# A change to a kernel

A Trainium2 kernel in Tile for eight cores. Each change is traced through the code before it is run; then its result is given, and at the end why.

## The inputs

From the reference program:

~~~python
D_MODEL = 1024
BATCH = 1
SEQ = 256
DEPTH = 2
N_HEADS = 16
HEAD_DIM = D_MODEL // N_HEADS
D_FF = 4 * D_MODEL
N_MIXERS = 2
N_A_LAYERS = (DEPTH + 1) // 2
N_B_LAYERS = DEPTH // 2
NUM_BUCKETS = 32
MAX_DISTANCE = 128
MOBA_BLOCK = 256
MOBA_TOPK = 3
MOBA_Q_CHUNK = 64
DSA_Q_LORA = 256
DSA_KV_LORA = 256
IDX_HEADS = 8
IDX_DIM = 64
DSA_TOPK_MAX = 256
DSA_Q_CHUNK = 128
DSA_IN_DIM = DSA_Q_LORA + DSA_KV_LORA + IDX_DIM + IDX_HEADS
EPS = 1e-6
NEG = -1e30
kernel_name = "hybrid_moba_dsa_decoder"
_drawn_inputs = setup_float32
def setup_float32(seed: int = 0) -> dict:
    key = jax.random.key(0)
    ks = jax.random.split(key, 20)
    D, H, Dh = D_MODEL, N_HEADS, HEAD_DIM
    nrm = lambda k, shape, s: jax.random.normal(k, shape, jnp.float32) * s
    gain = lambda k, shape: 1.0 + 0.05 * jax.random.normal(k, shape, jnp.float32)
    return {
        "x": nrm(ks[0], (BATCH, SEQ, D), 1.0),
        "rel_bias": nrm(ks[1], (NUM_BUCKETS, H), 0.2),
        "ln_attn": gain(ks[2], (DEPTH, D)),
        "ln_mlp": gain(ks[3], (DEPTH, D)),
        "moba_w_qkv": nrm(ks[4], (N_A_LAYERS, D, 3 * D), D ** -0.5),
        "moba_w_o": nrm(ks[5], (N_A_LAYERS, D, D), D ** -0.5),
        "dsa_w_in": nrm(ks[6], (N_B_LAYERS, D, DSA_IN_DIM), D ** -0.5),
        "dsa_g_q": gain(ks[7], (N_B_LAYERS, DSA_Q_LORA)),
        "dsa_g_kv": gain(ks[8], (N_B_LAYERS, DSA_KV_LORA)),
        "dsa_w_uq": nrm(ks[9], (N_B_LAYERS, DSA_Q_LORA, H * Dh), DSA_Q_LORA ** -0.5),
        "dsa_w_qi": nrm(ks[10], (N_B_LAYERS, DSA_Q_LORA, IDX_HEADS * IDX_DIM), DSA_Q_LORA ** -0.5),
        "dsa_w_uk": nrm(ks[11], (N_B_LAYERS, H, Dh, DSA_KV_LORA), DSA_KV_LORA ** -0.5),
        "dsa_w_uv": nrm(ks[12], (N_B_LAYERS, H, DSA_KV_LORA, Dh), DSA_KV_LORA ** -0.5),
        "dsa_w_o": nrm(ks[13], (N_B_LAYERS, H * Dh, D), (H * Dh) ** -0.5),
        "mlp_w_up": nrm(ks[14], (DEPTH, D, D_FF), D ** -0.5),
        "mlp_w_down": nrm(ks[15], (DEPTH, D_FF, D), 0.5 * D_FF ** -0.5),
        "final_norm": gain(ks[16], (D,)),
    }
def setup_float32(seed=0):
    import zlib
    import numpy as np
    out = dict(_drawn_inputs(seed))
    spreads = {}
    factors = {'dsa_g_kv': 3.604}
    for name, (base, spread) in spreads.items():
        noise = np.random.default_rng([zlib.crc32(name.encode()), seed]).standard_normal(out[name].shape)
        drawn = base * np.exp(spread * noise) if base else spread * noise
        out[name] = __import__('jax').numpy.asarray(drawn.astype(out[name].dtype))
    for name, factor in factors.items():
        out[name] = (out[name] * factor).astype(out[name].dtype)
    return out
def setup_inputs():
    return {k: jnp.asarray(v).astype(jnp.bfloat16) for k, v in setup_float32(0).items()}
~~~

## The kernel

This version passes the check below. Parts that the changes do not touch are left out, as marked.

~~~python
import math
import ml_dtypes
import numpy as np
import concourse.bass as bass
from concourse import mybir
BF = mybir.dt.bfloat16
F32 = mybir.dt.float32
A = mybir.AluOpType
AF = mybir.ActivationFunctionType
AX = mybir.AxisListType.X
ALL8 = ("core_a", "core_b", "hbm")
G = [list(range(8))]
NEG = -1e30
EPS = 1e-6
def input_shard_spec():
    return {
        "moba_w_o": (None, None, ALL8),
        "mlp_w_up": (None, None, ALL8),
        "mlp_w_down": (None, ALL8, None),
    }
def _consts():
    eye = np.eye(128, dtype=np.float32)
    j128 = eye[::-1]
    j1 = np.zeros((128, 128), np.float32)
    for half in range(2):
        for h in range(4):
            for i in range(16):
                j1[half * 64 + h * 16 + i, h * 32 + half * 16 + 15 - i] = -1
    rep = np.zeros((128, 128), np.float32)
    rep[:] = np.tile(np.eye(32, dtype=np.float32), (4, 4))
    blk = np.zeros((128, 64), np.float32)
    blk[:64] = np.kron(np.eye(16, dtype=np.float32), np.ones((4, 4), np.float32))
    sel = np.zeros((128, 4, 64), np.float32)
    for c in range(4):
        for r in range(8):
            for i in range(16):
                sel[r * 16 + i, c, i * 4 + c] = 1
    sel = sel.reshape(128, 256)
    d = 255 - np.arange(512)
    n = np.maximum(d, 0)
    nf = np.maximum(n, 1).astype(np.float32)
    large = 16 + (np.log(nf / np.float32(16)) / np.float32(math.log(8)) * np.float32(16)).astype(np.int32)
    b = np.where(n < 16, n, np.minimum(large, 31))
    oh = np.zeros((33, 512), np.float32)
    oh[:32] = (np.arange(32)[:, None] == b[None]) & (d >= 0)[None]
    oh[32] = np.where(d < 0, np.float32(NEG), 0)
    eyes = np.concatenate([eye, j128], 1).astype(ml_dtypes.bfloat16)
    pack = np.concatenate([j1, rep, blk, sel], 1).astype(ml_dtypes.bfloat16)
    caus = np.where(np.arange(256)[:, None] >= np.arange(256)[None], 0, NEG).astype(ml_dtypes.bfloat16)
    return eyes, pack, oh.astype(ml_dtypes.bfloat16), caus
def kernel(tc, ins, outs):
    nc = tc.nc
    E = mybir.EngineType
    with tc.manual_schedule(engines={E.PE, E.Activation, E.DVE}):
        _kernel(tc, nc, ins, outs[0])
def _kernel(tc, nc, ins, out):
    x = ins["x"]
    eyes_np, pack_np, oh_np, caus_np = _consts()
    eyes_d = nc.inline_tensor(eyes_np, name="consteyes")
    pack_d = nc.inline_tensor(pack_np, name="constpack")
    oh_d = nc.inline_tensor(oh_np, name="constbucket")
    caus_d = nc.inline_tensor(caus_np, name="constcausal")
    tdram = nc.dram_tensor("bias_scratch", [16, 512], BF)
    mm = nc.tensor.matmul
    V, S, PL = nc.vector, nc.scalar, nc.gpsimd
    H2 = range(2)
    with tc.sbuf_pool(name="sb", bufs=1) as pool, tc.sbuf_pool(name="wk", bufs=2) as wk, \
            tc.psum_pool(name="ps", bufs=7) as pp:
        def ps(shape=(128, 512), dt=F32):
            return pp.tile(list(shape), dt, name="ps", tag="ps")
        def T(shape, dt, name, tag=None):
            return pool.tile(list(shape), dt, name=name, tag=tag or name)
        def W(shape, dt, name, bufs=2):
            return wk.tile(list(shape), dt, name=name, tag=name, bufs=bufs)
        def after(load, gate):
            tc.add_manual_dep(
                load.ins, gate.ins.name,
                mybir.DependencyInfo(mybir.DependencyClass.Sync, mybir.DependencyReason.DATA), reason="load order")
        def in_turn(later, earlier):
            tc.add_manual_dep(
                later.ins, earlier.ins.name,
                mybir.DependencyInfo(mybir.DependencyClass.NoSync, mybir.DependencyReason.DATA), reason="Pool order")
        def sync_load(o, i, gate=None):
            d_ = nc.sync.dma_start(out=o, in_=i)
            if gate is not None:
                after(d_, gate)
            return d_
        warm = T([128, 2], F32, "warm")
        V.memset(warm[:], 0.0)
# ... lines 90 to 95 left out
        nc.scalar.dma_start(out=eyes[:], in_=eyes_d[:])
        ident, j128 = eyes[:, 0:128], eyes[:, 128:256]
        gl = T([42, 128], BF, "gl")
        nc.scalar.dma_start(out=gl[0:16], in_=ins["ln_attn"][:, :].rearrange("l (k p) -> (l k) p", p=128))
        rb = T([33, 16], BF, "rb")
        nc.scalar.dma_start(out=rb[0:32], in_=ins["rel_bias"][:, :])
        oh = T([33, 512], BF, "oh")
        nc.scalar.dma_start(out=oh[:], in_=oh_d[:])
        wqkv = [T([128, 8, 128], BF, f"wqkv{b}") for b in range(3)]
        def load_qkv(b, gate=None):
            sync_load(wqkv[b][:], ins["moba_w_qkv"][0][:, bass.ds(pid * 128 + b * 1024, 128)]
                      .rearrange("(k p) c -> p k c", p=128), gate)
        load_qkv(0)
        load_qkv(1)
        sync_load(xt[1][:], x[0, 128:256, :])
        zb = T([128, 512], BF, "zb")
        V.memset(zb[:], 0.0)
        V.memset(rb[32:33], 1.0)
        pdum = pp.tile([128, 512], F32, name="pdum", tag="pdum", bufs=1)
        def keep_warm(n):
            for _ in range(n):
                mm(pdum[:], zb[:, 0:128], zb[:], start=True, stop=True)
        onesf = T([128, 128], F32, "onesf")
        V.memset(onesf[:], 1.0)
        mhalf = T([128, 2], F32, "mhalf")
        V.memset(mhalf[:], -0.5)
        epst = T([128, 1], F32, "epst")
        V.memset(epst[:], EPS)
        identf = T([128, 128], F32, "identf")
        V.tensor_copy(identf[:], ident)
        def rsqrt(dst, src):
            n, w = src.shape
            PL.tensor_tensor(dst, src, mhalf[0:n, 0:w], op=A.pow)
        rs = T([128, 2], F32, "rs")
        ss = T([128, 4], F32, "ss")
        pgl, ptb = ps([128, 42], BF), ps([2, 384])
        xp = [[ps([128, 8 // n, 128], BF) for _ in range(n)] for n in (4, 4)]
        gT = T([128, 42], F32, "gT")
        def transpose_x(t, ks=range(8)):
            for k in ks:
                nc.tensor.transpose(xp[t][k % len(xp[t])][:, k // len(xp[t])], xt[t][:, k * 128:(k + 1) * 128], ident)
        def square_x(t):
            junk = W([128, 1024], BF, "junk", 1)
            S.activation(junk[:, 0:512], xt[t][:, 0:512], AF.Square, scale=1.0 / 32, accum_out=ss[:, t:t + 1])
            V.tensor_tensor_reduce(out=junk[:, 512:1024], in0=xt[t][:, 512:1024], in1=xt[t][:, 512:1024],
                                   scale=1.0 / 1024, scalar=EPS, op0=A.mult, op1=A.add, accum_out=ss[:, 2 + t:3 + t])
        def mean_x(t):
            PL.tensor_tensor(ss[:, 2 + t:3 + t], ss[:, 2 + t:3 + t], ss[:, t:t + 1], op=A.add)
            rsqrt(rs[:, t:t + 1], ss[:, 2 + t:3 + t])
        xT = [[(T([128, 128], BF, f"xh{t}{k}"), T([128, 128], BF, f"xl{t}{k}")) for k in range(8)] for t in H2]
        def split_hi(t, k):
            S.activation(xT[t][k][0][:], xp[t][k % len(xp[t])][:, k // len(xp[t])], AF.Copy, scale=gT[:, k:k + 1])
        def split_lo(t, k):
            V.scalar_tensor_tensor(xT[t][k][1][:], xp[t][k % len(xp[t])][:, k // len(xp[t])], gT[:, k:k + 1], xT[t][k][0][:],
                                   op0=A.mult, op1=A.subtract)
        QT, KT, Vv = [None] * 2, [None] * 2, [None] * 2
        rbc, rd = [None] * 2, [None] * 2
        def row_scale_v(t):
            rd[t] = W([128, 128], F32, "rd")
            V.tensor_scalar(rd[t][:], identf[:], rs[:, t:t + 1], None, op0=A.mult)
        prow = [None] * 2
        def row_scale_mm(t):
            mm(prow[t][:], onesf[:], rd[t][:], start=True, stop=True)
        def row_scale_copy(t):
            rbc[t] = T([128, 128], F32, f"rbc{t}")
            S.copy(rbc[t][:], prow[t][:])
        def project(b, t, p=None, ks=range(8)):
            p = p or ps([128, 128])
            for k in ks:
                for e in H2:
                    if b < 2:
                        mm(p[:], wqkv[b][:, k], xT[t][k][e][:], start=k + e == 0, stop=k + e == 8)
                    else:
                        mm(p[:], xT[t][k][e][:], wqkv[2][:, k], start=k + e == 0, stop=k + e == 8)
            return p
        def finish(b, t, p):
            v = T([128, 128], F32, f"qkv{b}{t}")
            if b == 0:
                V.scalar_tensor_tensor(v[:], p[:], 0.125, rbc[t][:], op0=A.mult, op1=A.mult)
                QT[t] = v
            elif b == 1:
                V.tensor_tensor(v[:], p[:], rbc[t][:], op=A.mult)
                KT[t] = v
            else:
                S.activation(v[:], p[:], AF.Copy, scale=rs[:, t:t + 1])
                Vv[t] = v
        strip = T([128, 2, 256], BF, "strip")
        def scores(t):
            nk = 128 * (t + 1)
            r = []
            for h in H2:
                hs = slice(h * 64, h * 64 + 64)
                p = ps([128, 256])
                for kt in range(t + 1):
                    mm(p[:, kt * 128:(kt + 1) * 128], QT[t][hs], KT[kt][hs], start=kt == 0, stop=False,
                       skip_group_check=True)
                r.append(p)
            for h in H2:
                last = mm(r[h][:, :nk], j128, strip[:, h, 256 - nk:256], start=False, stop=True, skip_group_check=True)
            return r, last
        nms = [T([128, 8], F32, f"nm{t}") for t in H2]
        Ps = [[T([128, 256], F32, f"P{t}{h}") for h in H2] for t in H2]
        PTs = [T([128, 2, 2, 128], F32, f"PT{t}", tag=f"pr{t}") for t in H2]
        def sm_max(t, h, pS):
            nk = 128 * (t + 1)
            V.reduce_max(nms[t][:, h:h + 1], pS[h][:, :nk], axis=AX, negate=True)
        def sm_exp(t, h, pS):
            nk = 128 * (t + 1)
            S.activation(Ps[t][h][:, :nk], pS[h][:, :nk], AF.Exp, bias=nms[t][:, h:h + 1],
                         accum_out=nms[t][:, 2 + h:3 + h])
        def sm_norm(t, h):
            nk = 128 * (t + 1)
            V.reciprocal(nms[t][:, 4 + h:5 + h], nms[t][:, 2 + h:3 + h])
            V.tensor_scalar(Ps[t][h][:, :nk], Ps[t][h][:, :nk], nms[t][:, 4 + h:5 + h], None, op0=A.mult)
        def transpose_p(t):
            for h in H2:
                p = ps([128, 2, 128])
                for kt in range(t + 1):
                    nc.tensor.transpose(p[:, kt], Ps[t][h][:, kt * 128:(kt + 1) * 128], identf[:])
                if h ^ t:
                    S.copy(PTs[t][:, h, :t + 1], p[:, :t + 1])
                else:
                    V.tensor_copy(PTs[t][:, h, :t + 1], p[:, :t + 1])
# ... lines 219 to 266 left out
        def load_up(l, gate):
            for k in range(4):
                sync_load(wup[l][:, 2 * k:2 * k + 2], ins["mlp_w_up"][l][256 * k:256 * (k + 1), :]
                          .rearrange("(k p) c -> p k c", p=128), gate)
        def load_down(l, gate, js=range(4)):
            for j in js:
                sync_load(wdn[l][:, j], ins["mlp_w_down"][l][128 * j:128 * (j + 1), :], gate)
# ... lines 274 to 334 left out
        def split_x(src, gcol, i, t):
            xs = T([128, 2, 128], BF, f"xs{i}{t}")
            S.activation(xs[:, 0], src, AF.Copy, scale=gcol)
            xlast[0] = V.scalar_tensor_tensor(xs[:, 1], src, gcol, xs[:, 0], op0=A.mult, op1=A.subtract)
            return xs
        def gather_x(xs, i, t):
            xa = T([128, 8, 2, 128], BF, f"xa{i}{t}")
            with tc.collective(replica_groups=G, shared_outs=[xa[:]], sems=1, stream=f"half{t}") as cc:
                inc = cc.remote_dma_broadcast_einops(xa[:], xs[:], remote_sem=cc.sems[0], repeat="R p e f -> S p R e f")
                cc.wait_inc(cc.sems[0], inc, acquire=[xa[:]])
            return xa
        def square_T(xT_):
            sq = W([128, 128], F32, "sq")
            S.activation(sq[:] if len(xT_.shape) == 2 else sq[:].rearrange("p (u f) -> p u f", u=2), xT_, AF.Square)
            return sq
# ... lines 350 to 363 left out
        def give_x(xT_, t):
            xw = T([128, 8, 16], F32, f"xw{t}")
            with tc.collective(replica_groups=G, shared_outs=[xw[:]], sems=1, stream=f"give{t}") as cc:
                inc = cc.remote_dma_broadcast_einops(xw[:], xT_.rearrange("p (s t) -> p s t", s=8),
                                                     remote_sem=cc.sems[0], rearrange="R p S t -> S p R t")
                in_turn(cc.last_trigger, sent[-1])
                sent.append(cc.last_trigger)
                cc.wait_inc(cc.sems[0], inc, acquire=[xw[:]])
            return xw
        x1a, s81 = [None] * 2, [None] * 2
        pa = [T([128, 2, 9, 64], F32, f"pa{t}") for t in H2]
        def out_proj(t):
            p = ps([128, 128])
            mm(p[:], xo[:, t], ident, start=True, stop=False)
            for k in range(8):
                for e in H2:
                    mm(p[:], wo1[:, k], oTa[t][:, k, e], start=False, stop=k + e == 8)
            xs = split_x(p[:], gown[:, 0:1], 0, t)
            V.tensor_copy(pa[t][:, :, 8], p[:].rearrange("p (u f) -> p u f", u=2))
            x1a[t] = gather_x(xs, 0, t)
# ... lines 384 to 397 left out
        def up0(t, j2, between=None):
            p = ps([128, 2, 128])
            for j in H2:
                if j and between is not None:
                    between()
                for k in range(8):
                    for e in H2:
                        c0 = (2 * j2 + j) * 128
                        last = mm(p[:, j], wup[0][:, k, c0:c0 + 128], x1a[t][:, k, e],
                                  start=k + e == 0, stop=k + e == 8)
            js = slice(2 * j2, 2 * j2 + 2)
            hh = hT[t]
            r = W([128, 2, 128], F32, "r")
            S.activation(r[:], p[:], AF.Relu)
            S.activation(hh[:, js, 0], r[:], AF.Square)
            r2 = W([128, 2, 128], F32, "r2")
            V.tensor_tensor(r2[:], r[:], r[:], op=A.mult)
            V.tensor_tensor(hh[:, js, 1], r2[:], hh[:, js, 0], op=A.subtract)
            return last
        def norm2_mm(t):
            p = ps([128, 128])
            mm(p[:], onesf[0:8, :], s81[t][:], start=True, stop=True)
            return p
        def norm2_fin(t, p):
            v = T([128, 128], F32, f"r2bc{t}")
            V.tensor_scalar(v[:], p[:], 1.0 / 1024, EPS, op0=A.mult, op1=A.add)
            V.reciprocal(v[:], v[:])
            r2bc.append(v)
# ... lines 426 to 428 left out
        def down0(t, js, pd):
            for n in range(4):
                for m2 in H2:
                    m = 2 * n + m2
                    for j in js:
                        for e in H2:
                            last = mm(pd[n][:, m2], wdn[0][:, j, m * 128:(m + 1) * 128], hT[t][:, j, e],
                                      start=m2 + j + e == 0, stop=j + e == 4, skip_group_check=True)
            return last
        def scale0(t, n, p):
            return V.tensor_tensor(
                prs[t][:, :, 2 * n:2 * n + 2].rearrange("p u m f -> p m u f"),
                p[:].rearrange("p m (u f) -> p m u f", u=2),
                r2bc[t][:].rearrange("p (u f) -> p u f", u=2).unsqueeze(1).broadcast_to((128, 2, 2, 64)),
                op=A.mult)
        sent = []
        def exchange0(t):
            q = pa[t]
            with tc.collective(replica_groups=G, shared_outs=[q[:, u, 0:8] for u in H2], sems=2,
                               stream=f"half{t}") as cc:
                incs = [cc.remote_dma_broadcast_einops(q[:, u, 0:8], prs[t][:, u], remote_sem=cc.sems[u],
                                                       rearrange="R p S f -> S p R f") for u in H2]
                sent.append(cc.last_trigger)
                for u in H2:
                    cc.wait_inc(cc.sems[u], incs[u], acquire=[q[:, u, 0:8]])
        x2T = [T([128, 128], F32, f"x2T{t}") for t in H2]
        def reduce2(t, u):
            V.tensor_reduce(x2T[t][:, 64 * u:64 * u + 64], pa[t][:, u].rearrange("p r f -> p f r"), axis=AX, op=A.add)
        gate1a = up0(0, 0, lambda: attend(1))
        x3p = T([128, 8, 2, 64], BF, "x3p")
        PL.memset(x3p[:], 0.0)
        s81[0] = sum_x(pa[0][:, :, 8], 0, 0, sq00)
        win = T([128, 8, 584], BF, "win")
        def load_win(ks, gate):
            for k in ks:
                sync_load(win[:, 2 * k:2 * k + 2], ins["dsa_w_in"][0][256 * k:256 * (k + 1), :]
                          .rearrange("(k p) c -> p k c", p=128), gate)
        load_win((0, 1), gate1a)
        gate1 = up0(0, 1)
        out_proj(1)
        sq1 = square_T(pa[1][:, :, 8])
        load_win((2, 3), gate1)
        cp = T([128, 576], BF, "cp")
        j1, rep, blk = cp[:, 0:128], cp[:, 128:256], cp[0:64, 256:320]
        sel = cp[:, 320:576].rearrange("p (c n) -> p c n", c=4)
        sync_load(cp[:], pack_d[:], gate1)
        repf = T([64, 128], F32, "repf")
        wqi = T([128, 2, 512], BF, "wqi")
        sync_load(wqi[:], ins["dsa_w_qi"][0].rearrange("(k p) c -> p k c", p=128), gate1)
        cmask = T([32, 256], BF, "cmask")
        for t in H2:
            sync_load(cmask[t * 16:(t + 1) * 16], caus_d[bass.ds(pid * 16 + 128 * t, 16), :], gate1)
        gk = T([128, 2], BF, "gk")
        sync_load(gk[:], ins["dsa_g_kv"][0].rearrange("(p b) -> p b", b=2), gate1)
        wuq = T([128, 2, 1024], BF, "wuq")
        for c in H2:
            sync_load(wuq[:, c], ins["dsa_w_uq"][0][128 * c:128 * (c + 1), :], gate1)
        norm2_fin(0, norm2_mm(0))
        p = ps([16, 512])
        mm(p[:], rb[:], oh[:], start=True, stop=True)
        tb = T([16, 512], BF, "tb")
        V.tensor_copy(tb[:], p[:])
        nc.sync.dma_start(out=tdram[:, :], in_=tb[:])
        pd = [ps([128, 2, 128]) for _ in range(4)]
        down0(0, (0, 1), pd)
        s81[1] = sum_x(pa[1][:, :, 8], 0, 1, sq1)
        gate3 = down0(0, (2, 3), pd)
        for n in range(4):
            gate3 = scale0(0, n, pd[n])
# ... lines 498 to 508 left out
        for half in H2:
            for g in range(4):
                s_ = tdram[4 * g:4 * g + 1, bass.ds(240 - 128 * half - pid * 16, 256)].copy()
                s_ = bass.AP(tensor=s_.tensor, offset=s_.offset, ap=[[512, 4], [1, 16], [1, 256]])
                in_turn(sync_load(b1[half * 64:(half + 1) * 64, g], s_, gate3), wuv_load)
        x2a, s82 = [None] * 2, [None] * 2
        for u in H2:
            reduce2(0, u)
        pn = norm2_mm(1)
        up0(1, 1)
        xs = split_x(x2T[0][:], gown[:, 1:2], 1, 0)
        x2a[0] = gather_x(xs, 1, 0)
        wo2 = T([128, 8, 1024], BF, "wo2")
        def load_wo2(ks, gate):
            for k in ks:
                sync_load(wo2[:, k], ins["dsa_w_o"][0][128 * k:128 * (k + 1), :], gate)
        sq0 = square_T(x2T[0][:])
        norm2_fin(1, pn)
        pd = [ps([128, 2, 128]) for _ in range(4)]
        down0(1, (0, 1), pd)
        down0(1, (2, 3), pd)
        for n in range(4):
            scale0(1, n, pd[n])
        exchange0(1)
        gkf = T([128, 2], F32, "gkf")
        gk8 = T([128, 2], F32, "gk8")
        wki = T([128, 8, 2, 64], BF, "wki", tag="wqkv2")
        V.tensor_copy(repf[:], rep[0:64])
        V.tensor_copy(gkf[:], gk[:])
        V.tensor_scalar(gk8[:], gk[:], -0.125, None, op0=A.mult)
        for a_ in H2:
            V.tensor_copy(wki[:, :, a_], win[:, :, 512:576])
        keep_warm(2)
        s82[0] = sum_x(x2T[0][:], 1, 0, sq0)
        keep_warm(1)
        ckv = [None] * 2
        ckvT = T([128, 2, 256], BF, "ckvT")
        def key_index(p, t, us):
            for k in range(8):
                for e in H2:
                    g_ = mm(p[:, us], wki[:, k].rearrange("p a d -> p (a d)"), x2h(t, us, k, e),
                            start=k + e == 0, stop=k + e == 8)
            return g_
        def x2h(t, us, k, e):
            return x2a[0][:, k, e] if t == 0 else x2a[1][:, us.start // 64, k, e]
        kiT = [T([128, 128], F32, f"kiT{t}") for t in H2]
        kn = T([128, 6], F32, "kn")
        kd = [T([128, 128], F32, f"kd{t}") for t in H2]
        rkbc = T([128, 256], F32, "rkbc")
        def key_norm(t, p):
            V.tensor_scalar(kn[:, t:t + 1], p[:], 1.0 / 1024, EPS, op0=A.mult, op1=A.add)
            rsqrt(kn[:, 2 + t:3 + t], kn[:, t:t + 1])
        def key_diag(t):
            V.tensor_scalar(kd[t][:], identf[:], kn[:, 2 + t:3 + t], None, op0=A.mult)
        def key_row(t):
            p = ps([128, 128])
            mm(p[:], onesf[:], kd[t][:], start=True, stop=True)
            S.copy(rkbc[:, t * 128:(t + 1) * 128], p[:])
        def key_eps():
            PL.tensor_scalar(kn[:, 4:6], kn[:, 0:2], EPS, None, op0=A.mult)
        def inv_norm(dst, msq, emx):
            first = PL.tensor_tensor(msq, msq, emx, op=A.add)
            rsqrt(dst, msq)
            return first
        def latent_mm(t):
            p = ps([128, 256])
            for k in range(8):
                if t == 0:
                    mm(p[:], x2a[0][:, k, 0], win[:, k, 256:512], start=k == 0, stop=k == 7)
            for u in range(2 * t):
                for k in range(8):
                    mm(p[64 * u:64 * u + 64], x2a[1][:, u, k, 0], win[:, k, 256:512], start=k == 0, stop=k == 7)
            return p
        def latent_sq(t, p):
            sq = W([128, 256], F32, "sqk", 1)
            a = T([128, 4], F32, f"sk{t}")
            S.activation(sq[:], p[:], AF.Square, scale=1.0 / 16, accum_out=a[:, 0:1])
            return a
        def latent_norm(t, a):
            inv_norm(a[:, 3:4], a[:, 0:1], kn[:, 4 + t:5 + t])
        def latent_fin(t, p, a):
            v = T([128, 256], BF, f"ckv{t}")
            S.activation(v[:], p[:], AF.Copy, scale=a[:, 3:4])
            ckv[t] = v
        def latent_t(t):
            p = ps([128, 2, 128], BF)
            for c in H2:
                nc.tensor.transpose(p[:, c], ckv[t][:, c::2], ident)
            for c in H2:
                S.activation(ckvT[:, c, t * 128:(t + 1) * 128], p[:, c], AF.Copy, scale=gk8[:, c:c + 1])
        x2o = T([128, 8, 2, 32], BF, "x2o")
        s8o = T([8, 32], F32, "s8o")
        V.tensor_copy(x2o[:, :, :, 0:16], x2a[0][:, :, :, bass.ds(pidv * 16, 16)])
        p = ps([128, 128])
        key_index(p, 0, slice(0, 128))
        norm0 = ps([128, 1])
        mm(norm0[:], s82[0][:], onesf[0:8, 0:1], start=True, stop=True)
        S.copy(kiT[0][:], p[:])
        pk0 = latent_mm(0)
        keep_warm(1)
        xs1 = T([128, 2, 128], BF, "xs11")
        x2a[1] = T([128, 2, 8, 2, 64], BF, "xa11")
        xo1 = T([128, 8, 2, 16], BF, "xo1")
        for u in H2:
            us = slice(64 * u, 64 * u + 64)
            reduce2(1, u)
            if u == 0:
                V.tensor_scalar(kn[:, 0:1], norm0[:], 1.0 / 1024, EPS, op0=A.mult, op1=A.add)
                rsqrt(kn[:, 2:3], kn[:, 0:1])
            own1 = xo1[:, 4 * u:4 * u + 4].rearrange("p s e i -> p e s i")
            x2q = x2T[1][:, us].rearrange("p (s i) -> p s i", s=4)
            xsq = xs1[:, :, us].rearrange("p e (s i) -> p e s i", s=4)
            if u:
                S.activation(own1[:, 0], x2q, AF.Copy, scale=gown[:, 1:2])
                V.scalar_tensor_tensor(own1[:, 1], x2q, gown[:, 1:2], own1[:, 0], op0=A.mult, op1=A.subtract)
                V.tensor_copy(xsq, own1)
            else:
                xg = T([128, 64], F32, "xg")
                S.activation(xs1[:, 0, us], x2T[1][:, us], AF.Copy, scale=gown[:, 1:2])
                S.activation(xg[:], x2T[1][:, us], AF.Copy, scale=gown[:, 1:2])
                PL.tensor_tensor(xs1[:, 1, us], xg[:], xs1[:, 0, us], op=A.subtract)
                PL.tensor_copy(own1, xsq)
        with tc.collective(replica_groups=G, shared_outs=[x2o[:, :, :, 16:32], x2a[1][:, 0], x2a[1][:, 1]], sems=3,
                           stream="own") as cc:
            dsts = [x2o[:, :, :, 16:32], x2a[1][:, 0], x2a[1][:, 1]]
            incs = [cc.remote_dma_broadcast_einops(dsts[0], xo1[:],
                                                   remote_sem=cc.sems[0], rearrange="R p S e i -> S p R e i")]
            incs += [cc.remote_dma_broadcast_einops(dsts[1 + u], xs1[:, :, 64 * u:64 * u + 64],
                                                    remote_sem=cc.sems[1 + u], repeat="R p e f -> S p R e f")
                     for u in H2]
            sent.append(cc.last_trigger)
            for d_, s_, i_ in zip(dsts, cc.sems, incs):
                cc.wait_inc(s_, i_, acquire=[d_])
        s82[1] = sum_x(x2T[1][:], 1, 1)
        xw = [give_x(x2T[t][:], t) for t in H2]
        key_diag(0)
        keep_warm(1)
        key_row(0)
        psc = ps([128, 256])
        mm(psc[:], rep[0:32], cmask[:], start=True, stop=False, skip_group_check=True)
        pq = []
        for c in H2:
            p = ps([128, 32])
            for k in range(8):
                for e in H2:
                    mm(p[:], win[:, k, c * 128:(c + 1) * 128], x2o[:, k, e], start=k + e == 0, stop=k + e == 8)
            pq.append(p)
        pw = ps([64, 8])
        for k in range(8):
            mm(pw[:], x2o[:, k].rearrange("p e t -> p (e t)"), win[:, k, 576:584], start=k == 0, stop=k == 7)
        cqT = T([128, 2, 2, 32], BF, "cqT")
        def split_q(c):
            S.activation(cqT[:, c, 0], pq[c][:], AF.Copy, scale=gT[:, 40 + c:41 + c])
            return V.scalar_tensor_tensor(cqT[:, c, 1], pq[c][:], gT[:, 40 + c:41 + c], cqT[:, c, 0],
                                          op0=A.mult, op1=A.subtract)
        pki = ps([128, 128])
        wi = T([64, 8], F32, "wi")
        split_q(0)
        V.tensor_copy(wi[:], pw[:])
        glast = split_q(1)
        a0 = latent_sq(0, pk0)
        key_index(pki, 1, slice(0, 64))
        norm1 = ps([128, 1])
        mm(norm1[:], s82[1][:], onesf[0:8, 0:1], start=True, stop=True)
        wd = T([64, 2, 4, 32], F32, "wd")
        V.tensor_tensor(wd[:], wi[:].rearrange("p (j a) -> p a j", a=2).unsqueeze(3).broadcast_to((64, 2, 4, 32)),
                        repf[0:64, 0:32].unsqueeze(1).unsqueeze(1).broadcast_to((64, 2, 4, 32)), op=A.mult)
        key_norm(1, norm1)
        key_eps()
        latent_norm(0, a0)
        p = ps([128, 4, 32])
        for c in H2:
            for e in H2:
                for j in range(4):
                    mm(p[:, j], wqi[:, c, j * 128:(j + 1) * 128], cqT[:, c, e], start=c + e + j == 0, stop=c + e == 2,
                       skip_group_check=True)
        qiT = T([128, 128], F32, "qiT")
        S.copy(qiT[:], p[:].rearrange("p j q -> p (j q)"))
        gate2 = key_index(pki, 1, slice(64, 128))
        S.copy(kiT[1][:], pki[:])
        key_diag(1)
        for t in H2:
            V.tensor_copy(s8o[:, t * 16:(t + 1) * 16], s82[t][:, bass.ds(pidv * 16, 16)])
        load_wo2(range(8), glast)
        load_up(1, gate2)
        load_down(1, gate2)
        gfb = T([64, 256], BF, "gfb")
        s_ = ins["final_norm"][0:256]
        s_ = bass.AP(tensor=s_.tensor, offset=s_.offset, ap=[[0, 16], [256, 4], [1, 256]])
        sync_load(gfb[:], s_, gate2)
        pcs = [ps([128, 256]) for _ in H2]
        def index_scores(t):
            for a_ in H2:
                hs = slice(a_ * 64, a_ * 64 + 64)
                mm(pcs[a_][:, t * 128:(t + 1) * 128], qiT[hs], kiT[t][hs], start=True, stop=True)
        rl = [T([128, 256], F32, f"rl{a_}") for a_ in H2]
        wl = T([128, 2, 4, 32], F32, "wl")
        def relu_key(t):
            fs = slice(t * 128, t * 128 + 128)
            for a_ in H2:
                V.scalar_tensor_tensor(rl[a_][:, fs], pcs[a_][:, fs], 0.0, rkbc[:, fs], op0=A.max, op1=A.mult)
        def weigh(t):
            fs = slice(t * 128, t * 128 + 128)
            for a_ in H2:
                mm(psc[:, fs], wl[:, a_].rearrange("p r q -> p (r q)"), rl[a_][:, fs], start=False, stop=a_ == 1,
                   skip_group_check=True)
        index_scores(0)
        relu_key(0)
        key_row(1)
        p = ps([128, 2, 32])
        for a_ in H2:
            mm(p[:, a_], wd[:, a_].rearrange("p j q -> p (j q)"), repf[0:64, 0:32], start=True, stop=True)
        S.copy(wl[:], p[:].unsqueeze(2).broadcast_to((128, 2, 4, 32)))
        index_scores(1)
        relu_key(1)
        weigh(0)
        weigh(1)
        pct = ps([32, 256])
        def query_latent(ks):
            for k in ks:
                mm(pct[:], x2o[:, k, 0], win[:, k, 0:256], start=k == 0, stop=k == 7, skip_group_check=True)
        sw = [T([128, 256], F32, "sw0"), T([128, 256], F32, "sw1")]
        m8 = T([128, 8, 8], F32, "m8")
        cur = psc
        for i in range(8):
            V.max(m8[:, i], cur[:])
            V.match_replace(sw[i % 2][:], m8[:, i], cur[:], -3e38)
            cur = sw[i % 2]
        unsel = T([128, 256], BF, "unsel")
        V.tensor_scalar(unsel[:], cur[:], -2e38, -NEG, op0=A.is_gt, op1=A.mult)
        pmx = ps([32, 1])
        mm(pmx[:], s8o[:], onesf[0:8, 0:1], start=True, stop=True)
        query_latent(range(8))
        pk1 = latent_mm(1)
        keep_warm(3)
        sqc = T([32, 256], F32, "sqc")
        a = T([32, 8], F32, "sq_")
        S.activation(a[:, 1:2], pmx[:], AF.Copy, scale=EPS / 1024, bias=EPS * EPS)
        S.activation(sqc[:], pct[:], AF.Square, scale=1.0 / 16, accum_out=a[:, 0:1])
        in_turn(inv_norm(a[:, 4:5], a[:, 0:1], a[:, 1:2]), sent[-1])
        latent_fin(0, pk0, a0)
        cqn = T([32, 256], BF, "cqn")
        S.activation(cqn[:], pct[:], AF.Copy, scale=a[:, 4:5])
        a1 = latent_sq(1, pk1)
        latent_norm(1, a1)
        p = ps([128, 2, 32], BF)
        for c in H2:
            nc.tensor.transpose(p[:, c], cqn[:, c * 128:(c + 1) * 128], ident[0:32, 0:32])
        cqb = T([128, 2, 32], BF, "cqb")
        for c in H2:
            S.activation(cqb[:, c], p[:, c], AF.Copy, scale=gT[:, 40 + c:41 + c])
        latent_t(0)
        qnT = T([128, 8, 32], BF, "qnT")
        p = ps([128, 8, 32])
        for j in range(8):
            for c in H2:
                mm(p[:, j], wuq[:, c, j * 128:(j + 1) * 128], cqb[:, c], start=c == 0, stop=c == 1)
        S.copy(qnT[:], p[:])
        keep_warm(1)
        latent_fin(1, pk1, a1)
        qlT = T([128, 2, 8, 2, 32], BF, "qlT", tag="wqkv1")
        for a_ in H2:
            p = ps([128, 2, 8, 32])
            for c in H2:
                for j in range(8):
                    mm(p[:, c, j], wuk[a_ * 64:(a_ + 1) * 64, j, c::2],
                       qnT[a_ * 64:(a_ + 1) * 64, j], start=True, stop=True)
            S.copy(qlT[:, :, :, a_], p[:])
        latent_t(1)
        keep_warm(3)
        qlTf = qlT[:].rearrange("p c j a q -> p c (j a q)")
        x2w = T([128, 8, 32], F32, "x2w")
        for t in H2:
            S.copy(x2w[:, :, t * 16:(t + 1) * 16], xw[t][:])
        pl, Pg = [], []
        nm = T([128, 12], F32, "nm2")
        for g in range(4):
            p = ps([128, 256])
            for c in H2:
                mm(p[:], qlTf[:, c, g * 128:(g + 1) * 128], ckvT[:, c], start=c == 0, stop=False)
            mm(p[:], j1, b1[:, g], start=False, stop=True)
            pl.append(p)
        p3 = []
        for mh in H2:
            p = ps([128, 4, 32])
            mm(p[:].rearrange("p m t -> p (m t)"), identf[:], x2w[:, 4 * mh:4 * mh + 4].rearrange("p m t -> p (m t)"),
               start=True, stop=False, skip_group_check=True)
            p3.append(p)
        keep_warm(1)
        def masked(g):
            L = W([128, 256], F32, "L", 4)
            V.tensor_tensor_reduce(out=L[:], in0=pl[g][:], in1=unsel[:], scale=1.0, scalar=3e38,
                                   op0=A.add, op1=A.min, accum_out=nm[:, g:g + 1])
            P = W([128, 256], BF, "Pb", 4)
            S.activation(P[:], L[:], AF.Exp, scale=-1.0, bias=nm[:, g:g + 1], accum_out=nm[:, 4 + g:5 + g])
            Pg.append(P)
        P2T = T([128, 2, 4, 128], BF, "P2T", tag="wqkv0")
        olT = T([128, 2, 512], BF, "olT", tag="hT1")
        o2T = T([128, 8, 32], BF, "o2T")
        def norm_p(g):
            V.tensor_scalar(Pg[g][:], Pg[g][:], nm[:, 8 + g:9 + g], None, op0=A.mult)
        def inv_p(g):
            V.reciprocal(nm[:, 8 + g:9 + g], nm[:, 4 + g:5 + g])
        def trans_p(g):
            pt = ps([128, 2, 128], BF)
            for t in H2:
                nc.tensor.transpose(pt[:, t], Pg[g][:, t * 128:(t + 1) * 128], ident)
            return pt
        def copy_p(g, pt, act):
            (S.copy if act else V.tensor_copy)(P2T[:, :, g], pt[:])
        def mix(gp):
            fs = slice(gp * 256, gp * 256 + 256)
            for c in H2:
                p = ps([128, 256])
                for t in H2:
                    mm(p[:], ckv[t][:, c::2], P2T[:, t].rearrange("p g r -> p (g r)")[:, fs],
                       start=t == 0, stop=t == 1)
                if c:
                    S.activation(olT[:, c, fs], p[:], AF.Copy, scale=gkf[:, c:c + 1])
                else:
                    V.tensor_scalar(olT[:, c, fs], p[:], gkf[:, c:c + 1], None, op0=A.mult)
        def heads(gp):
            p = ps([128, 4, 32])
            for h in range(8 * gp, 8 * gp + 8):
                a_, j = h % 2, h // 2
                for c in H2:
                    mm(p[a_ * 64:(a_ + 1) * 64, j - 4 * gp], wuv[:, h, c], olT[:, c, h * 32:(h + 1) * 32],
                       start=c == 0, stop=c == 1)
            V.tensor_copy(o2T[:, 4 * gp:4 * gp + 4], p[:])
        def project2(kh, mh):
            for m in range(4):
                for k in range(4 * kh, 4 * kh + 4):
                    mm(p3[mh][:, m], wo2[:, k, (4 * mh + m) * 128:(4 * mh + m + 1) * 128], o2T[:, k],
                       start=False, stop=kh == 1 and k == 7, skip_group_check=True)
        for g in range(3):
            masked(g)
# ... lines 845 to 858 left out
        pt3 = trans_p(3)
        copy_p(2, pt2, False)
        copy_p(3, pt3, False)
        mix(0)
        mix(1)
# ... lines 864 to 870 left out
        def send_x3(mh):
            x3s = T([128, 4, 32], BF, f"x3s{mh}")
            V.tensor_tensor(x3s[:], p3[mh][:],
                            gT[:, 24 + 4 * mh:28 + 4 * mh].unsqueeze(2).broadcast_to((128, 4, 32)), op=A.mult)
            xa = T([128, 8, 4, 32], BF, f"x3a{mh}", tag=f"xa0{mh}")
            with tc.collective(replica_groups=G, shared_outs=[xa[:]], sems=1, stream=f"x3{mh}") as cc:
                inc = cc.remote_dma_broadcast_einops(xa[:], x3s[:], remote_sem=cc.sems[0],
                                                     repeat="R p e f -> S p R e f")
                cc.wait_inc(cc.sems[0], inc, acquire=[xa[:]])
            x3a.append(xa)
        def spread_x3(mh):
            S.activation(sq[:, 4 * mh:4 * mh + 4], p3[mh][:], AF.Square)
            for c in (2 * mh, 2 * mh + 1):
                m0 = 2 * (c % 2)
                src = p3[mh][:, m0:m0 + 2].rearrange("p m (t i) -> p m t i", t=2)
                V.tensor_copy(x3q[:, 2 * c:2 * c + 2, :, :, c], src)
        def residual(t):
            for m in range(8):
                mm(p4[t][:, (m % 2) * 128:(m % 2 + 1) * 128], x3p[:, m, t], ident,
                   start=m == 0, stop=False, skip_group_check=True)
        def select(t):
            for c in range(4):
                mm(p4[t][:], sel[:, c], pa1[t][:, c * 256:(c + 1) * 256], start=False, stop=c == 3,
                   skip_group_check=True)
# ... lines 895 to 904 left out
        def norm3():
            p = ps([16, 2])
            for t in H2:
                mm(p[:, t:t + 1], sr[:, t * 16:(t + 1) * 16], onesf[:, 0:1], start=True, stop=True)
            r3 = T([16, 2], F32, "r3")
            V.tensor_scalar(r3[:], p[:], 1.0 / 1024, EPS, op0=A.mult, op1=A.add)
            V.reciprocal(r3[:], r3[:])
            with tc.collective(replica_groups=G, shared_outs=[r3g[:]], sems=1, stream="norm") as cc:
                inc = cc.remote_dma_broadcast_einops(r3g[:], r3[:], remote_sem=cc.sems[0], repeat="R p f -> S (R p) f")
                cc.wait_inc(cc.sems[0], inc, acquire=[r3g[:]])
# ... lines 915 to 931 left out
        pa1 = [T([128, 1024], BF, f"pa1{t}", tag=f"xt{t}") for t in H2]
        def exchange1(t, nh, fs):
            q = pa1[t]
            with tc.collective(replica_groups=G, shared_outs=[q[:, fs]], sems=1, stream=f"half{(t + nh) % 2}") as cc:
                inc = cc.remote_dma_broadcast_einops(q[:, fs], pr1s[t][:, fs], remote_sem=cc.sems[0],
                                                     rearrange="R (S q) f -> S (R q) f")
                cc.wait_inc(cc.sems[0], inc, acquire=[q[:, fs]])
        pr1s = []
        for t in H2:
# ... lines 941 to 988 left out
~~~

## The check

Each version is built for the chip and then run in the instruction-level simulator with its race detector on. The run must end, and the outputs must be finite and agree with the reference within bounds. A version can fail by a data race, a semaphore race, a deadlock, NaN or inf, wrong values, a read of memory that it has not written, or a refusal by the build. The simulator fills memory that was never written with NaN and refuses most reads of bytes that still belong to an earlier tile. Tile gives a tile its slot at its first write; tiles of one tag take their slots in the order in which the code first writes them, while other ready work may be reordered; a deadlock over slots is found when the kernel is built. The race detector takes semaphore waits and drains, with what follows from them, as order. Queue order serves between TensorE's matmuls and transposes, except in the row-tile case below; on another engine it does not order a compute instruction's write after an earlier compute instruction's read, whatever the distance. It also counts as data races, when nothing orders them, two engines on one PSUM bank and 32-partition quadrant, reads included; two matmuls from different row tiles of one tiling mode into one bank and quadrant; and two Pool instructions in which different Q7 cores both read or both write the same 16 partitions, the cores being counted from each operand's start partition. A wait on an engine's compute instruction covers its earlier compute instructions. Most reads of SBUF or PSUM bytes last written under another tensor's name are refused, padding included.

## Change 1, to the kernel above

~~~diff
--- before.py
+++ after.py
@@ -46,7 +46,8 @@
     oh[32] = np.where(d < 0, np.float32(NEG), 0)
     eyes = np.concatenate([eye, j128], 1).astype(ml_dtypes.bfloat16)
     pack = np.concatenate([j1, rep, blk, sel], 1).astype(ml_dtypes.bfloat16)
-    caus = np.where(np.arange(256)[:, None] >= np.arange(256)[None], 0, NEG).astype(ml_dtypes.bfloat16)
+    caus = np.where(np.arange(256)[:, None] >= np.arange(256)[None], -np.arange(256)[None] * 2.0 ** -100,
+                    NEG).astype(ml_dtypes.bfloat16)
     return eyes, pack, oh.astype(ml_dtypes.bfloat16), caus
 def kernel(tc, ins, outs):
     nc = tc.nc
@@ -117,10 +118,12 @@
                 mm(pdum[:], zb[:, 0:128], zb[:], start=True, stop=True)
         onesf = T([128, 128], F32, "onesf")
         V.memset(onesf[:], 1.0)
-        mhalf = T([128, 2], F32, "mhalf")
+        mhalf = T([128, 32], F32, "mhalf")
         V.memset(mhalf[:], -0.5)
         epst = T([128, 1], F32, "epst")
         V.memset(epst[:], EPS)
+        epsf = T([8, 128], F32, "epsf")
+        V.memset(epsf[:], EPS / 1024)
         identf = T([128, 128], F32, "identf")
         V.tensor_copy(identf[:], ident)
         def rsqrt(dst, src):
@@ -644,8 +647,10 @@
         key_diag(0)
         keep_warm(1)
         key_row(0)
-        psc = ps([128, 256])
-        mm(psc[:], rep[0:32], cmask[:], start=True, stop=False, skip_group_check=True)
+        pst = ps([64, 128])
+        for t in H2:
+            mm(pst[32 * t:32 * t + 32], rep[0:32, 0:32], cmask[:, t * 128:t * 128 + 128], start=True, stop=False,
+               skip_group_check=True)
         pq = []
         for c in H2:
             p = ps([128, 32])
@@ -667,6 +672,9 @@
         V.tensor_copy(wi[:], pw[:])
         glast = split_q(1)
         a0 = latent_sq(0, pk0)
+        sqT = T([128, 2, 32], F32, "sqT")
+        for c in H2:
+            S.activation(sqT[:, c], pq[c][:], AF.Square, scale=1.0 / 16)
         key_index(pki, 1, slice(0, 64))
         norm1 = ps([128, 1])
         mm(norm1[:], s82[1][:], onesf[0:8, 0:1], start=True, stop=True)
@@ -708,10 +716,15 @@
             for a_ in H2:
                 V.scalar_tensor_tensor(rl[a_][:, fs], pcs[a_][:, fs], 0.0, rkbc[:, fs], op0=A.max, op1=A.mult)
         def weigh(t):
-            fs = slice(t * 128, t * 128 + 128)
             for a_ in H2:
-                mm(psc[:, fs], wl[:, a_].rearrange("p r q -> p (r q)"), rl[a_][:, fs], start=False, stop=a_ == 1,
+                mm(pst[32 * t:32 * t + 32], wl[:, a_, 0], rl[a_][:, t * 128:t * 128 + 128], start=False, stop=a_ == 1,
                    skip_group_check=True)
+        def weigh_all():
+            p = ps([128, 256])
+            mm(p[:], rep[0:32], cmask[:], start=True, stop=False)
+            for a_ in H2:
+                mm(p[:], wl[:, a_].rearrange("p r q -> p (r q)"), rl[a_][:], start=False, stop=a_ == 1)
+            return p
         index_scores(0)
         relu_key(0)
         key_row(1)
@@ -720,52 +733,37 @@
             mm(p[:, a_], wd[:, a_].rearrange("p j q -> p (j q)"), repf[0:64, 0:32], start=True, stop=True)
         S.copy(wl[:], p[:].unsqueeze(2).broadcast_to((128, 2, 4, 32)))
         index_scores(1)
+        p = ps([128, 32])
+        mm(p[:], epsf[:], s8o[:], start=True, stop=False)
+        for c in H2:
+            mm(p[:], onesf[:], sqT[:, c], start=False, stop=c == 1)
+        rq = T([128, 2, 32], F32, "rq")
+        S.activation(rq[:, 0], p[:], AF.Copy, bias=EPS * EPS)
+        in_turn(PL.tensor_tensor(rq[:, 1], rq[:, 0], mhalf[:], op=A.pow), sent[-1])
+        cqb = T([128, 2, 32], BF, "cqb")
+        PL.tensor_tensor(cqb[:], cqT[:, :, 0], rq[:, 1:2].broadcast_to((128, 2, 32)), op=A.mult)
         relu_key(1)
         weigh(0)
         weigh(1)
-        pct = ps([32, 256])
-        def query_latent(ks):
-            for k in ks:
-                mm(pct[:], x2o[:, k, 0], win[:, k, 0:256], start=k == 0, stop=k == 7, skip_group_check=True)
-        sw = [T([128, 256], F32, "sw0"), T([128, 256], F32, "sw1")]
-        m8 = T([128, 8, 8], F32, "m8")
-        cur = psc
-        for i in range(8):
-            V.max(m8[:, i], cur[:])
-            V.match_replace(sw[i % 2][:], m8[:, i], cur[:], -3e38)
+        sw = [T([64, 128], F32, "sw0"), T([64, 128], F32, "sw1")]
+        m8 = [T([64, 8 * n], F32, f"m8{n}") for n in (7, 1)]
+        cur = pst
+        for i in range(7):
+            V.max(m8[0][:, 8 * i:8 * i + 8], cur[:])
+            V.match_replace(sw[i % 2][:], m8[0][:, 8 * i:8 * i + 8], cur[:], -3e38)
             cur = sw[i % 2]
-        unsel = T([128, 256], BF, "unsel")
-        V.tensor_scalar(unsel[:], cur[:], -2e38, -NEG, op0=A.is_gt, op1=A.mult)
-        pmx = ps([32, 1])
-        mm(pmx[:], s8o[:], onesf[0:8, 0:1], start=True, stop=True)
-        query_latent(range(8))
+        V.max(m8[1][:], cur[:])
         pk1 = latent_mm(1)
-        keep_warm(3)
-        sqc = T([32, 256], F32, "sqc")
-        a = T([32, 8], F32, "sq_")
-        S.activation(a[:, 1:2], pmx[:], AF.Copy, scale=EPS / 1024, bias=EPS * EPS)
-        S.activation(sqc[:], pct[:], AF.Square, scale=1.0 / 16, accum_out=a[:, 0:1])
-        in_turn(inv_norm(a[:, 4:5], a[:, 0:1], a[:, 1:2]), sent[-1])
-        latent_fin(0, pk0, a0)
-        cqn = T([32, 256], BF, "cqn")
-        S.activation(cqn[:], pct[:], AF.Copy, scale=a[:, 4:5])
-        a1 = latent_sq(1, pk1)
-        latent_norm(1, a1)
-        p = ps([128, 2, 32], BF)
-        for c in H2:
-            nc.tensor.transpose(p[:, c], cqn[:, c * 128:(c + 1) * 128], ident[0:32, 0:32])
-        cqb = T([128, 2, 32], BF, "cqb")
-        for c in H2:
-            S.activation(cqb[:, c], p[:, c], AF.Copy, scale=gT[:, 40 + c:41 + c])
-        latent_t(0)
         qnT = T([128, 8, 32], BF, "qnT")
         p = ps([128, 8, 32])
         for j in range(8):
             for c in H2:
                 mm(p[:, j], wuq[:, c, j * 128:(j + 1) * 128], cqb[:, c], start=c == 0, stop=c == 1)
+        latent_fin(0, pk0, a0)
         S.copy(qnT[:], p[:])
-        keep_warm(1)
-        latent_fin(1, pk1, a1)
+        a1 = latent_sq(1, pk1)
+        latent_norm(1, a1)
+        latent_t(0)
         qlT = T([128, 2, 8, 2, 32], BF, "qlT", tag="wqkv1")
         for a_ in H2:
             p = ps([128, 2, 8, 32])
@@ -774,8 +772,28 @@
                     mm(p[:, c, j], wuk[a_ * 64:(a_ + 1) * 64, j, c::2],
                        qnT[a_ * 64:(a_ + 1) * 64, j], start=True, stop=True)
             S.copy(qlT[:, :, :, a_], p[:])
+        psc = weigh_all()
+        keep_warm(3)
+        latent_fin(1, pk1, a1)
         latent_t(1)
-        keep_warm(3)
+        keep_warm(2)
+        mrg = T([128, 64], F32, "mrg")
+        thr = T([128, 1], F32, "thr")
+        p = ps([128, 2, 56])
+        for t in H2:
+            mm(p[:, t], repf[32 * t:32 * t + 32], m8[0][32 * t:32 * t + 32], start=t == 0, stop=True,
+               skip_group_check=True)
+        m56 = T([128, 2, 56], F32, "m56")
+        S.copy(m56[:], p[:])
+        V.tensor_tensor(mrg[:, 16:64], m56[:, 0, 8:56], m56[:, 1, 55:7:-1], op=A.max)
+        p = ps([128, 2, 8])
+        for t in H2:
+            mm(p[:, 1 - t], repf[32 * t:32 * t + 32], m8[1][32 * t:32 * t + 32], start=t == 0, stop=True,
+               skip_group_check=True)
+        V.tensor_tensor(mrg[:, 0:16].rearrange("p (t f) -> p t f", t=2), m56[:, :, 0:8], p[:, :, ::-1], op=A.max)
+        V.tensor_reduce(thr[:], mrg[:], axis=AX, op=A.min)
+        unsel = T([128, 256], BF, "unsel")
+        V.tensor_scalar(unsel[:], psc[:], thr[:], -NEG, op0=A.is_lt, op1=A.mult)
         qlTf = qlT[:].rearrange("p c j a q -> p c (j a q)")
         x2w = T([128, 8, 32], F32, "x2w")
         for t in H2:
~~~

### Trace

1. The diff, hunk by hunk.
 - `caus`: the unmasked zeros become -j·2^-100.
 - `mhalf` grows from [128,2] to [128,32]; `epsf` [8,128] F32 is new, set by a DVE memset.
 - `psc`'s first matmul becomes two K=32 matmuls into `pst` [64,128], tag ps, one per 32-partition quadrant.
 - `sqT` [128,2,32] F32 takes squares of `pq[c]` on ScalarE.
 - `weigh` writes `pst`; `weigh_all` builds a full [128,256] tile later.
 - The query norm moves to a PE sum, `rq`, a Pool pow and a Pool multiply into `cqb`; `pct`, `pmx`, `sqc`, `cqn` and its transposes go.
 - Top-64 search: seven rounds plus one max over [64,128], into `m8[0]` [64,56] and `m8[1]` [64,8].
 - After `qlT`: `weigh_all`, `keep_warm`, `latent_t(1)`, then two merge tiles [128,2,56] and [128,2,8], `m56`, `mrg`, `thr`, `unsel`.

2. `caus`. Does bf16 hold -j·2^-100 exactly? j goes to 255, which needs eight significant bits, and bf16 has eight. A score that is exactly 0 after the relu gets a distinct key, lower index first; for any ordinary nonzero score the addend is below its rounding. Values are finite and normal.

3. `mhalf` and `epsf`. `rsqrt` reads `mhalf[0:n, 0:w]`, still inside; the new pow reads all of [128,32], which `V.memset(mhalf[:], -0.5)` covers. `epsf[:]` is written whole before its only read. Both growths are small.

4. `pst` start. t=0 writes partitions 0-31, t=1 writes 32-63, both with `rep[0:32, 0:32]`, hence row tile 0 and column tiles 0 and 32. Does the second `start=True` wipe the first? On the Trainium skill's PSUM page a `first_mm` clears the bank only in the quadrants written, so quadrant 0 keeps its bits. `weigh(t)` then adds with K=128 (`wl[:, a_, 0]` is [128,32]), which spans all rows and is a different mode from K=32. The old `psc` mixed K=32 and K=128 too, but the reason it stands is that the rule concerns row tiles of one mode.

5. `sqT` and the norm. `sqT[:, c]` = (pq/16)², written before the PE reads it. The sum is `epsf[:]`ᵀ`s8o[:]` (K=8: EPS/1024 times the sum) plus the ones-matmul of two `sqT` halves, [128,32] with each row equal. `s8o` is filled by `V.tensor_copy(s8o[:, t*16:...])` earlier. Adding EPS² and raising to -0.5 reproduces the removed formula; `cqT[:, :, 0]` already carries the gain `gT[:, 40+c]`, so `cqb` has the same meaning as before. Its K=8 matmul starts at row 0, and the following ones are K=128, so no two row tiles meet here.

6. Pool. The two new Pool operations start at partition 0 and touch SBUF only; each core reads the 16 partitions that it wrote itself. `in_turn(..., sent[-1])` runs after both `give_x` calls appended to `sent`, as the removed one did.

7. Slots of tag ps, seven. At `norm1`: pk0, pst, pq0, pq1, pw, pki and norm1 make seven, against old psc in place of pst. The next tile (`p` [128,4,32]) needs pw or a pq back; their readers `split_q`, `wi` and `sqT` stand earlier on ScalarE and DVE, and none waits for that tile. At `weigh_all`: pk1 and psc, with pst read by DVE only in round 0. Later pl (4) plus p3 (2) plus psc is seven, and psc's last reader `unsel` precedes `masked` on DVE and needs nothing later from PE. No cycle appears.

8. Search. Rounds 0, 3 and 6 write `m8[0]` columns 0:8, 24:32 and 48:56, then `V.max(m8[1][:], cur[:])` yields ranks 56-63. Are all 64 columns written before use? Yes, by the seven rounds and the last max. For queries with fewer than 64 visible keys the threshold is the mask value or lower, and masked keys are then not marked by `unsel`; the bias `oh[32]` through `b1` still puts 1e30 on them.

9. Merge arithmetic. The top 64 of two sorted lists is max(a_i, b_63-i). `m56[:, 0, 8:56]` with `m56[:, 1, 55:7:-1]` pairs i=8 with 55, up to i=55 with 8. `p[:, 1-t]` places list B's tail at index 0 and A's at 1, and `::-1` reverses them, so a_0 meets b_63 and b_0 meets a_63. The pairing is right, and each DVE instruction has one PSUM input at most.

10. Merge matmuls. The lines are `mm(p[:, t], repf[32 * t:32 * t + 32], m8[0][32 * t:32 * t + 32], start=t == 0, ...)`. For t=0 the operands start at SBUF partition 0, K=32, so row tile 0. For t=1 they start at partition 32, K=32, so row tile 32. Both have M=128, hence the same 32×128 mode. Where do they write? p[:, 0] is bytes 0-223 and p[:, 1] bytes 224-447 of one 2 KiB bank, on all 128 partitions, so all four quadrants are shared.

11. Does anything order these two? Both are consecutive on TensorE. The t=1 operands come from the same `m8[0]` tile as t=0's, so the DVE wait is met before the first matmul; no wait on the first matmul's completion stands between them. Queue order is not enough across row tiles: the Trainium skill's PSUM page says different row tiles cannot access one bank at the same time and that software must keep them apart, with `PSUM_COLLISION` measured. Disjoint columns do not help, since the rule is by bank and quadrant.

12. Could the unchanged code's pattern clear this? In `index_scores` each K=64 half writes its own `pcs[a_]`, in `scores` its own `p` per h, and in the `qlT` loop its own `p` per `a_`. In the `wd` matmuls both halves use rows 0:64. So the row tiles are kept in separate banks everywhere printed; only the merge shares one.

13. The [128,2,8] tile repeats the conflict with `m8[1]`, rows 0 and 32, one bank. It comes after the first.

14. Remaining places. `psc` and `pst` come from differently shaped matmuls, so the threshold key could differ in its last bit; that would touch one key of 64 and is only possible. `unsel` reads `thr` after its reduce on the same engine, which Tile guards with a semaphore.

15. Weighing. Hidden lines do not bear on the merge. The certain fault is two unordered matmuls from row tiles 0 and 32 into one bank and the same quadrants, present on every schedule; the rounding doubt ranks far below. The forecast is a data race at the first merge tile.

Verdict before the run: it fails with a data race (chance of passing: 6 in 100).

### Result

The version failed with a data race.

~~~text
concourse.bass_interp.WorkerRaceCondition: Worker process crashed during simulation: 2 (exit code 1), 3 (exit code 1), 4 (exit code 1), 5 (exit code 1), 6 (exit code 1), 7 (exit code 1), 8 (exit code 1)
Worker 2 raised bass_rust.PsumBankConflict: PSUM bank conflict (core 1): PE WRITE(ps_1363) and the earlier PE WRITE(ps_1363) both use PSUM bank 1, partitions 0-31, and nothing orders them: the earlier instruction is PE instruction #1262 and engine PE is only synchronized with PE instructions through #1243. PSUM collision: two Tensor Engine matmuls from different row tiles (stationary operands at SBUF partitions 0 and 32, tiling mode 32x128) write the same PSUM bank quadrant (partitions 0-127 and 0-127) without ordering. The PE array runs different row tiles of one tiling mode concurrently; on  [cut]
Prior Instruction I-1364 :  PE Matmult wait:S[DVE_88]>=118 out=[dt.float32@ps_1363_set:[[112, 128], [1, 56]]] in=[dt.float32@m87_1243_set:[[56, 32], [1, 56]], dt.float32@repf_654_set:[[128, 32], [1, 128]]] start_tensor_calc=True stop_tensor_calc=True tile_size=(32, 128) tile_position=(0, 0)  layer=timed_kernel
Current Instruction I-1365 :  PE Matmult out=[dt.float32@ps_1363_set+56:[[112, 128], [1, 56]]] in=[dt.float32@m87_1243_set+1792:[[56, 32], [1, 56]], dt.float32@repf_654_set+4096:[[128, 32], [1, 128]]] start_tensor_calc=False stop_tensor_calc=True tile_size=(32, 128) tile_position=(32, 0)  update:S[PE_88]+=4 layer=timed_kernel
Prior Instruction Traceback:
File "kernel.py", line 56, in kernel
_kernel(tc, nc, ins, outs[0])
File "kernel.py", line 784, in _kernel
mm(p[:, t], repf[32 * t:32 * t + 32], m8[0][32 * t:32 * t + 32], start=t == 0, stop=True,
~~~

## Trying a fix

Steps 10 and 11 found it: ps_1363 is the [128, 2, 56] tile, I-1364 and I-1365 its t=0 and t=1 matmuls at tile positions (0, 0) and (32, 0) in mode 32x128. Step 13's [128, 2, 8] tile needs the same cure: one PSUM tile per row tile.

~~~diff
--- before.py
+++ after.py
@@ -780,16 +780,16 @@
         mrg = T([128, 64], F32, "mrg")
         thr = T([128, 1], F32, "thr")
-        p = ps([128, 2, 56])
+        m56 = T([128, 2, 56], F32, "m56")
+        pm = [ps([128, 56]) for _ in H2]
         for t in H2:
-            mm(p[:, t], repf[32 * t:32 * t + 32], m8[0][32 * t:32 * t + 32], start=t == 0, stop=True,
-               skip_group_check=True)
-        m56 = T([128, 2, 56], F32, "m56")
-        S.copy(m56[:], p[:])
+            mm(pm[t][:], repf[32 * t:32 * t + 32], m8[0][32 * t:32 * t + 32], start=True, stop=True)
+        for t in H2:
+            S.copy(m56[:, t], pm[t][:])
         V.tensor_tensor(mrg[:, 16:64], m56[:, 0, 8:56], m56[:, 1, 55:7:-1], op=A.max)
-        p = ps([128, 2, 8])
+        pm = [ps([128, 8]) for _ in H2]
         for t in H2:
-            mm(p[:, 1 - t], repf[32 * t:32 * t + 32], m8[1][32 * t:32 * t + 32], start=t == 0, stop=True,
-               skip_group_check=True)
-        V.tensor_tensor(mrg[:, 0:16].rearrange("p (t f) -> p t f", t=2), m56[:, :, 0:8], p[:, :, ::-1], op=A.max)
+            mm(pm[t][:], repf[32 * t:32 * t + 32], m8[1][32 * t:32 * t + 32], start=True, stop=True)
+        for t in H2:
+            V.tensor_tensor(mrg[:, 8 * t:8 * t + 8], m56[:, t, 0:8], pm[1 - t][:, ::-1], op=A.max)
         V.tensor_reduce(thr[:], mrg[:], axis=AX, op=A.min)
         unsel = T([128, 256], BF, "unsel")
~~~

Each row tile now writes a bank of its own. The four merge tiles and psc take five of seven slots; pl and p3 take slots whose readers stand earlier, so no cycle over slots is expected. Each tensor_tensor still has one PSUM input at most and keeps the pairing of ranks f and 63-f. The main remaining risk is values: psc and pst may round differently at the threshold. That weighs moderately, as one key per query is affected. Chance of passing: 80 in 100.

The patched version passed the check.

The pass confirms that a bank for each row tile cures the fault, with no order added between the two matmuls; the patched version was not run on a chip. It gives up one `S.copy` and one `V.tensor_tensor` for two of each, and two more tiles of tag ps. The `m8[0]` and `m8[1]` parts of the patch ran together, so the pass does not prove that the `m8[1]` part was needed, nor that `psc` and `pst` round alike.

## Why change 1 failed

The deciding rule stands in the check's text and on the Trainium skill's PSUM page: matmuls from different row tiles of one tiling mode may not write one bank and quadrant unordered. Before the change, `psc` held all 256 keys of a query in one row, so the search needed no merge, and no printed matmul read partitions 32-63 as a row tile of its own.

A chip is harmed: the PSUM page measured error 1004 at four or more fp32 columns per matmul; these have 56.

The trace in hindsight. The forecast was right, and steps 10 and 11 decided it.

Step 13's second conflict, the [128,2,8] tile, was not reached in the failing version; the patched version gives its two matmuls a tile each as well.

Step 8 is right that masked keys are then not marked by `unsel`, whose test is `is_lt`, but its "or lower" cannot occur. Each 128-key half yields 64 values, so the merged 64 come from all 256 keys, none lower than the mask.

On step 7, the failing version had already been built when its simulation stopped, so its slots held no deadlock; the patched version's two extra tiles made none either. On step 14, the pass shows only that any difference in rounding stays within the bounds. Step 12 speaks of printed lines only; `attend` is unseen.

To carry over. When a change adds small-K matmuls that share a PSUM tile, compare the start partitions of their SBUF operands: different row tiles of one mode in one bank and quadrant need a wait or an explicit drain between them, or separate banks or quadrants, disjoint columns notwithstanding.
